# A change to a kernel

A Trainium2 kernel in Tile. Each change is traced through the code before it is run; then its result is given, and at the end why.

## The inputs

From the reference program:

~~~python
D_MODEL = 1024
BATCH = 1
SEQ = 4096
DEPTH = 1
DEC_BATCH = 1
DEC_SEQ = 1024
PAST_LEN = 128
N_MEM = 256
HEAD_DIM = 64
D_HY = 384
N_ATT_HEADS = 6
D_ATT = N_ATT_HEADS * HEAD_DIM
N_MEM_HEADS = 4
D_MEM = N_MEM_HEADS * HEAD_DIM
D_MIX = D_HY + D_ATT + D_MEM
D_IN = 3 * D_HY + 3 * D_ATT + D_MEM + D_MIX
FILTER_BANDS = 16
FILTER_EMB = 1 + 2 * FILTER_BANDS
FILTER_HIDDEN = 64
DECAY_TARGET = 1e-2
FAST_DECAY_PCT = 0.3
SLOW_DECAY_PCT = 1.5
DILATED_CONFIGS = ((128, 1), (512, 4), (2048, 16))
N_BUCKETS = 32
MAX_DISTANCE = 1024
RMS_EPS = 1e-6
NEG_INF = -1e30
kernel_name = 'hymba_hyena_dilated_memxattn_encoder'
_drawn_inputs = setup_inputs
def setup_inputs(seed: int = 0) -> dict:
    key = jax.random.key(seed)
    ks = jax.random.split(key, 24)
    f32 = jnp.float32
    nrm = lambda k, shape, s: jax.random.normal(k, shape, f32) * s
    gain = lambda k, shape: 1.0 + 0.02 * jax.random.normal(k, shape, f32)
    return {
        'x_prompt': jax.random.normal(ks[0], (BATCH, SEQ, D_MODEL), f32),
        'x_sample': jax.random.normal(ks[1], (DEC_BATCH, DEC_SEQ, D_MODEL), f32),
        'mem_prompt': jax.random.normal(ks[2], (BATCH, N_MEM, D_MODEL), f32),
        'mem_sample': jax.random.normal(ks[3], (DEC_BATCH, N_MEM, D_MODEL), f32),
        'norm_in': gain(ks[4], (DEPTH, D_MODEL)),
        'w_in': nrm(ks[5], (DEPTH, D_MODEL, D_IN), D_MODEL ** -0.5),
        'hy_conv_w': nrm(ks[6], (DEPTH, 3, 3 * D_HY), 3 ** -0.5),
        'hy_conv_b': nrm(ks[7], (DEPTH, 3 * D_HY), 0.02),
        'hy_filt_w1': nrm(ks[8], (DEPTH, FILTER_EMB, FILTER_HIDDEN), FILTER_EMB ** -0.5),
        'hy_filt_b1': nrm(ks[9], (DEPTH, FILTER_HIDDEN), 0.02),
        'hy_filt_freq': gain(ks[10], (DEPTH, FILTER_HIDDEN)),
        'hy_filt_w2': nrm(ks[11], (DEPTH, FILTER_HIDDEN, FILTER_HIDDEN), FILTER_HIDDEN ** -0.5),
        'hy_filt_b2': nrm(ks[12], (DEPTH, FILTER_HIDDEN), 0.02),
        'hy_filt_w3': nrm(ks[13], (DEPTH, FILTER_HIDDEN, 2 * D_HY), FILTER_HIDDEN ** -0.5),
        'hy_skip': nrm(ks[14], (DEPTH, D_HY), 1.0),
        'att_q_norm': gain(ks[15], (DEPTH, HEAD_DIM)),
        'att_k_norm': gain(ks[16], (DEPTH, HEAD_DIM)),
        'mem_norm': gain(ks[17], (DEPTH, D_MODEL)),
        'w_mem_kv': nrm(ks[18], (DEPTH, D_MODEL, 2 * D_MEM), D_MODEL ** -0.5),
        'mem_q_norm': gain(ks[19], (DEPTH, HEAD_DIM)),
        'mem_k_norm': gain(ks[20], (DEPTH, HEAD_DIM)),
        'w_out': nrm(ks[21], (DEPTH, D_MIX, D_MODEL), D_MIX ** -0.5),
        'rel_bias': nrm(ks[22], (N_BUCKETS, N_ATT_HEADS), 0.1),
    }
def setup_inputs(seed=0):
    import zlib
    import numpy as np
    out = dict(_drawn_inputs(seed))
    spreads = {}
    factors = {'norm_in': 3.165,
     'hy_conv_b': 3.739,
     'hy_filt_b1': 4.713,
     'hy_filt_freq': 6.913,
     'hy_filt_b2': 4.14,
     'att_q_norm': 49.01,
     'att_k_norm': 38.614,
     'mem_norm': 21.779,
     'mem_q_norm': 22.235,
     'mem_k_norm': 22.53,
     'rel_bias': 64.0}
    for name, (base, spread) in spreads.items():
        noise = np.random.default_rng([zlib.crc32(name.encode()), seed]).standard_normal(out[name].shape)
        drawn = base * np.exp(spread * noise) if base else spread * noise
        out[name] = __import__('jax').numpy.asarray(drawn.astype(out[name].dtype))
    for name, factor in factors.items():
        out[name] = (out[name] * factor).astype(out[name].dtype)
    return out
~~~

## The kernel

This version passes the check below. Parts that the changes do not touch are left out, as marked.

~~~python
import math
from contextlib import ExitStack
import numpy as np
import concourse.bass as bass
import concourse.tile as tile
from concourse import mybir
from concourse._compat import with_exitstack
from concourse.bass_isa import ReduceOp
from concourse.masks import make_identity
F32 = mybir.dt.float32
F32R = mybir.dt.float32r
F16 = mybir.dt.float16
I32 = mybir.dt.int32
AF = mybir.ActivationFunctionType
ALU = mybir.AluOpType
AX = mybir.AxisListType
PSUM = bass.MemoryType.PSUM
DRAM = bass.MemoryType.DRAM
P = 128
DM = 1024
KC = DM // P
DH = 384
H = 6
HM = 4
E = 64
NMEM = 256
EPS = 1e-6
NEG = -1e30
CONFIGS = ((128, 1), (512, 4), (2048, 16))
C_QH, C_QL, C_MQ, C_K = 0, 768, 1152, 1664
ROW = C_K + 768
E1 = E + 1
VH = H * E1
VW = VH + DH
YW = VH + H
N1 = 128
TWO_PI = 2.0 * math.pi
MAGIC = 12582912.0
def _split16(a):
    a = np.asarray(a, np.float64)
    hi = a.astype(np.float16)
    lo = (a - hi.astype(np.float64)).astype(np.float16)
    return hi, lo
def shape_constants(L):
    f32 = np.float32
    N = 2 * L
    NB = N // N1
# ... lines 48 to 59 left out
    def w_of(k1):
        ph = -TWO_PI * ((np.outer(n2, k2) / NB) % 1.0 + ((n2[:, None] * k1) % N) / N)
        return np.cos(ph), np.sin(ph)
    def real_of(k1):
        wr, wi = w_of(k1)
        return np.block([[wr, wi], [-wi, wr]]), np.block([[wr.T, -wi.T], [wi.T, wr.T]]) * 0.5
    q = P // (2 * NB)
    G = -(-K1 // q)
# ... lines 68 to 94 left out
def common_constants():
# ... lines 96 to 108 left out
    c["delta"] = np.ascontiguousarray(np.tile(np.abs(lin)[None, :], (P, 1)))
# ... lines 110 to 120 left out
    c["mask"] = np.tile(np.where(np.abs(rel) <= 64, 0.0, NEG).astype(np.float32)[None], (H, 1))
# ... lines 122 to 124 left out
IDLE_F, K_F, C_FFN = 50000, 2.6, 1800
K_C, IDLE_1, IDLE_2, IDLE_3, IDLE_M = 1.35, (34000, 28000), (9000, 16000), 18000, 60000
K_A, IDLE_A, GATE_IDLE = 0.77, 35000, 0
LAG_I, WS_BUFS = 7, 6
MIX, K_Q = 0.3, 0.77
AHEAD = 2
GP = 6000000
PREP_AT = 0, 2, 4, 6
def weave(tc, *streams):
    live = [[g, 0.0, p] for g, p in streams]
    while live:
        s = min(live, key=lambda v: v[1])
        tc.cur_priority = s[2]
        try:
            s[1] += next(s[0])
        except StopIteration:
            live.remove(s)
        s[2] = tc.cur_priority
def scaled(gen, k):
    for cost in gen:
        yield cost * (k() if callable(k) else k)
def pipe(n, *stages):
    for t in range(n + max(lag for lag, _ in stages)):
        for lag, stage in stages:
            if 0 <= t - lag < n:
                yield from stage(t - lag)
class Layer:
    def __init__(self, ctx, tc, x, out, seqs):
        self.tc, self.nc = tc, tc.nc
        self.x, self.out, self.seqs = x, out, seqs
        self.const = ctx.enter_context(tc.tile_pool(name="const", bufs=1))
        self.dram = ctx.enter_context(tc.tile_pool(name="dram", bufs=1, space=DRAM))
        self.hts, self.rows, self.vrows = {}, {}, {}
        self.yc, self.ym, self.gt = {}, {}, {}
        self.s_d, self.x0_d, self.as_d, self.bs, self.cv = {}, {}, {}, {}, {}
        self.kmT, self.vm, self.rn = {}, {}, {}
    def ld(self, out, in_):
        self.nc.sync.dma_start(out=out, in_=in_)
    def st(self, out, in_):
        self.nc.sync.dma_start(out=out, in_=in_)
    def rsqrt(self, pool, v, n, tag):
        nc = self.nc
        y = pool.tile([P, n], F32, tag=tag + "y", name="rs_y")
        t = pool.tile([P, n], F32, tag=tag + "t", name="rs_t")
        nc.vector.reciprocal(t, v)
        nc.scalar.activation(out=y, in_=t, func=AF.Sqrt)
        nc.vector.tensor_tensor(out=t, in0=y, in1=y, op=ALU.mult)
        nc.vector.scalar_tensor_tensor(out=t, in0=t, scalar=-0.5, in1=v, op0=ALU.mult, op1=ALU.mult)
        nc.vector.scalar_tensor_tensor(out=y, in0=t, scalar=1.5, in1=y, op0=ALU.add, op1=ALU.mult)
        return y
    def pow2(self, out, m):
        self.nc.vector.tensor_single_scalar(
            out=out.bitcast(I32), in_=m.bitcast(I32), scalar=0x7F800000, op=ALU.bitwise_and
        )
    def wsplit(self, pool, parts, S, gain=None, tag="ws", bufs=3):
        nc = self.nc
        n = len(parts)
        ws = []
        a = pool.tile([P, 4, 4], F32, tag=tag + "a", name="wsa", bufs=2)
        for j, (src, _, _) in enumerate(parts):
            w = pool.tile([P, KC, P], F32, tag=tag, name="ws", bufs=bufs)
            self.ld(w, src)
            if gain is not None:
                nc.gpsimd.tensor_tensor(out=w, in0=w, in1=gain.unsqueeze(2).to_broadcast([P, KC, P]), op=ALU.mult)
            nc.vector.tensor_reduce(
                out=a[:, 0, j:j + 1], in_=w, axis=AX.XY, op=ALU.max, apply_absolute_value=True
            )
            ws.append(w)
        nc.gpsimd.partition_all_reduce(a[:, 1, :n], a[:, 0, :n], P, ReduceOp.max)
        nc.vector.tensor_scalar_max(a[:, 1, :n], a[:, 1, :n], 1e-30)
        self.pow2(a[:, 2, :n], a[:, 1, :n])
        nc.vector.tensor_scalar_mul(S, a[:, 2, :n], 1.0 / 16.0)
        nc.vector.reciprocal(a[:, 3, :n], S)
        for j, (_, dhi, dlo) in enumerate(parts):
            w = ws[j]
            nc.scalar.activation(out=dhi, in_=w, func=AF.Identity, scale=a[:, 3, j:j + 1])
            for k in range(0, KC, 4):
                nc.vector.scalar_tensor_tensor(
                    out=dlo[:, k:k + 4], in0=w[:, k:k + 4], scalar=a[:, 3, j:j + 1], in1=dhi[:, k:k + 4],
                    op0=ALU.mult, op1=ALU.subtract,
                )
    def wparts(self, src, cols, dst):
        return [
            (src[:, c:c + P].rearrange("(k p) n -> p k n", p=P), dst[:, :, 0, d * P:(d + 1) * P],
             dst[:, :, 1, d * P:(d + 1) * P])
            for d, c in cols
        ]
    def mm3(self, out, lh, ll, rh, rl, n, pick_l, pick_r, cols=512):
        nc = self.nc
        for k in range(n):
            nc.tensor.matmul(out, pick_l(lh, k), pick_r(rh, k), start=(k == 0), stop=False)
            nc.tensor.matmul(out, pick_l(lh, k), pick_r(rl, k), start=False, stop=False)
            nc.tensor.matmul(out, pick_l(ll, k), pick_r(rh, k), start=False, stop=(k == n - 1))
            yield 3 * 0.425 * cols
    def setup(self):
        nc, c, x = self.nc, self.const, self.x
        self.ident = c.tile([P, P], F32, name="ident")
        make_identity(nc, self.ident)
        self.ident16 = c.tile([P, P], F16, name="ident16")
        nc.vector.tensor_copy(self.ident16, self.ident)
        self.ones = c.tile([P, P], F32, name="ones")
        nc.vector.memset(self.ones, 1.0)
        self.g_in = c.tile([P, KC], F32, name="g_in")
        self.ld(self.g_in, x["norm_in"][0].rearrange("(k p) -> p k", p=P))
        self.cinv = {}
        for i, (off, L) in enumerate(self.seqs):
            self.kmT[i] = c.tile([P, 2 * HM, NMEM], F16, name=f"kmT{i}")
            self.vm[i] = c.tile([P, 2, HM * E1 + HM * E], F16, name=f"vm{i}")
            self.rows[i] = self.dram.tile([L, ROW], F16, name=f"rows{i}")
            self.vrows[i] = self.dram.tile([L, VW], F16, name=f"vrows{i}")
            self.s_d[i] = self.dram.tile([3, P, L], F32, name=f"s_d{i}")
            self.x0_d[i] = self.dram.tile([3, P, L], F32, name=f"x0_d{i}")
            self.cv[i] = self.dram.tile([3, P, L], F32, name=f"cv{i}")
            NB = 2 * L // N1
            G = -(-65 // (P // (2 * NB)))
            self.as_d[i] = self.dram.tile([P, NB, 768], F16, name=f"as_d{i}")
            self.as_d[i, "k"] = self.dram.tile([P, NB, 768], F16, name=f"as_k{i}")
            self.bs[i] = self.dram.tile([P, G, 768], F16, name=f"bs{i}")
            self.yc[i] = [self.dram.tile([L, YW], F32, name=f"yc{i}_{j}") for j in range(3)]
            self.ym[i] = self.dram.tile([L, 256], F32, name=f"ym{i}")
            self.gt[i] = [self.dram.tile([P, KC, 512], F32, name=f"gt{i}_{b}") for b in range(L // 512)]
            for b in range(L // 512):
                self.hts[i, b] = self.dram.tile([P, 4, 16, P], F16, name=f"hts{i}_{b}")
    def setup_late(self):
        nc, c, x = self.nc, self.const, self.x
        self.g_mem = c.tile([P, KC], F32, name="g_mem")
        self.ld(self.g_mem, x["mem_norm"][0].rearrange("(k p) -> p k", p=P))
        self.S_v = c.tile([P, H], F32, name="S_v")
        self.S_mem = c.tile([P, 4], F32, name="S_mem")
        gains = c.tile([P, 4, E], F32, name="gains")
        for i, nm in enumerate(("att_q_norm", "att_k_norm", "mem_q_norm", "mem_k_norm")):
            self.ld(gains[:, i], x[nm][0].partition_broadcast(P))
        self.gk = c.tile([P, 2, E], F32, name="gk")
        nc.vector.tensor_tensor(out=self.gk, in0=gains[:, 0:4:2], in1=gains[:, 1:4:2], op=ALU.mult)
        a = c.tile([P, 2, 4], F32, name="gsc")
        for i in range(2):
            nc.vector.tensor_reduce(
                out=a[:, i, 0:1], in_=self.gk[:, i], axis=AX.X, op=ALU.max, apply_absolute_value=True
            )
        nc.vector.tensor_scalar_max(a[:, :, 0:1], a[:, :, 0:1], 1e-30)
        self.pow2(a[:, :, 1:2], a[:, :, 0:1])
        nc.vector.reciprocal(a[:, :, 2:3], a[:, :, 1:2])
        for i in range(2):
            nc.vector.tensor_scalar_mul(self.gk[:, i], self.gk[:, i], a[:, i, 2:3])
        self.lsc = c.tile([P, 2, 3], F32, name="lsc")
        nc.vector.tensor_scalar_mul(self.lsc[:, :, 0:1], a[:, :, 1:2], E ** -0.5)
        nc.vector.tensor_scalar_mul(self.lsc[:, :, 1:2], a[:, :, 2:3], E ** 0.5)
        nc.vector.tensor_scalar_mul(self.lsc[:, :, 2:3], a[:, :, 1:2], -(E ** -0.5))
        self.dft = c.tile([P, 4, P], F16, name="dft")
        self.ld(self.dft, x["dft"].rearrange("p (a b) -> p a b", a=4))
        for i in range(len(self.seqs)):
            self.cinv[i] = c.tile([P, 2, 64], F16, name=f"cinv{i}")
            self.ld(self.cinv[i], x[f"cinv{i}"].rearrange("p (a b) -> p a b", a=2))
    def norm_rows(self, pool, srcs, batch):
        nc = self.nc
        xts = []
        for src in srcs:
            xts.append(pool.tile([P, DM], F32, tag="xt", name="xt", bufs=4))
            self.ld(xts[-1], src)
        for t0 in range(0, len(srcs), batch):
            v = pool.tile([P, batch], F32, tag=f"nv{batch}", name="nv", bufs=2)
            xns = []
            for t in range(batch):
                xn = pool.tile([P, DM], F32, tag="xn", name="xn", bufs=4)
                nc.scalar.activation(out=xn, in_=xts[t0 + t], func=AF.Square, accum_out=v[:, t:t + 1])
                xns.append(xn.bitcast(F16))
            nc.vector.tensor_scalar(out=v, in0=v, scalar1=1.0 / DM, scalar2=EPS, op0=ALU.mult, op1=ALU.add)
            r = self.rsqrt(pool, v, batch, f"n{batch}")
            for t, xn in enumerate(xns):
                xt = xts[t0 + t]
                nc.scalar.activation(out=xn[:, :DM], in_=xt, func=AF.Identity, scale=r[:, t:t + 1])
                nc.vector.scalar_tensor_tensor(
                    out=xn[:, DM:], in0=xt, scalar=r[:, t:t + 1], in1=xn[:, :DM], op0=ALU.mult, op1=ALU.subtract
                )
                yield xn
    def prep_block(self, pool, i, b, hT, batch):
        srcs = [self.x[f"x{i}"][t * P:(t + 1) * P, :] for t in range(4 * b, 4 * b + 4)]
        for t, xn in enumerate(self.norm_rows(pool, srcs, batch)):
            self.nc.sync.dma_start_transpose(out=hT[:, t], in_=xn)
            if t == 3:
                self.st(self.hts[i, b], hT)
            yield
    def qkv_weights(self, pool, wpool):
        nc = self.nc
        self.hA = [pool.tile([P, 16, P], F16, tag=f"r{j}", name=f"hA{j}", bufs=1) for j in range(3)]
        self.wA = [
            pool.tile([P, KC, 2, w], F16, tag=f"w{j}", name=f"wA{j}", bufs=1) for j, w in enumerate((512, 512, 384))
        ]
        self.mem23 = pool
        win = self.x["w_in"][0]
        src_cols = (
            [1152 + P * j for j in range(3)] + [2304 + P * j for j in range(2)]
            + [1536 + P * j for j in range(3)] + [1920 + P * j for j in range(3)]
        )
        S = self.const.tile([P, 11], F32, name="S_w")
        self.S2 = self.const.tile([P, 16], F32, name="S2")
        self.Sr = Sr = self.const.tile([P, 16], F32, name="Sr")
        for js, wA in zip(((0, 1, 2, 3), (4, 5, 6, 7), (8, 9, 10)), self.wA):
            parts = self.wparts(win, [(d, src_cols[j]) for d, j in enumerate(js)], wA)
            self.wsplit(wpool, parts, S[:, js[0]:js[-1] + 1], self.g_in, bufs=4)
            for j in js:
                dst = Sr[:, 2 * j:2 * j + 2] if j < 8 else self.S_v[:, 2 * j - 16:2 * j - 14]
                nc.vector.tensor_copy(dst, S[:, j:j + 1].to_broadcast([P, 2]))
        nc.vector.scalar_tensor_tensor(out=self.S2, in0=Sr, scalar=1.0 / E, in1=Sr, op0=ALU.mult, op1=ALU.mult)
    def qkv(self, pool, ps, extra):
        nc = self.nc
        S2, Sr = self.S2, self.Sr
        tiles = [(i, b) for i, (off, L) in enumerate(self.seqs) for b in range(L // P)]
        starts = (0, 512, 1024)
        zss, hs = {}, {}
        def load(n):
            i, b = tiles[n]
            hs[n] = self.hA[n % 3]
            self.ld(hs[n], self.hts[i, b // 4][:, b % 4])
        def products(n, gi):
            c0, wA = starts[gi], self.wA[gi]
            w, h = wA.shape[3], hs[n]
            if gi == 0:
                if n + 1 < len(tiles):
                    load(n + 1)
                zss[n] = pool.tile([P, 1024], F32, tag="zs", name="zs", bufs=2)
            z = ps.tile([P, 512], F32, tag="d", name="z", bufs=2)
            yield from self.mm3(
                z[:, :w], 0, 1, 0, 1, KC, lambda a, k: h[:, KC * a + k, :], lambda a, k: wA[:, k, a, :], w
            )
            if c0 < 1024:
                nc.scalar.activation(out=zss[n][:, c0:c0 + w], in_=z[:, :w], func=AF.Copy)
            else:
                self.v_rows(pool, tiles[n], z)
            if gi == 1:
                self.qk_rows(pool, tiles[n], zss.pop(n))
        load(0)
        end = len(tiles) - 2
        for n in range(end):
            if n >= len(tiles) // 2:
                self.tc.cur_priority += 100000
                next(extra, None)
                self.tc.cur_priority -= 100000
            for gi in range(3):
                yield from products(n, gi)
            self.row_done(tiles[n])
        for gi in range(3):
            for n in range(end, len(tiles)):
                yield from products(n, gi)
            self.gate_fetch(gi)
        for t in tiles[end:]:
            self.row_done(t)
    def row_done(self, t):
        if (t[1] + 1) * P == self.seqs[t[0]][1]:
            self.done.add(t[0])
    def v_rows(self, pool, t, zv):
        nc = self.nc
        i, b = t
        vr = pool.tile([P, VW], F16, tag="vr", name="vr", bufs=2)
        vh = vr[:, :VH].rearrange("p (h e) -> p h e", e=E + 1)
        vz = zv[:, :DH].rearrange("p (h e) -> p h e", e=E)
        nc.gpsimd.memset(vh[:, :, E:E + 1], 1.0)
        nc.scalar.activation(out=vh[:, :, 0:E], in_=vz, func=AF.Copy)
        nc.vector.tensor_tensor(
            out=vr[:, VH:].rearrange("p (h e) -> p h e", e=E), in0=vz, in1=vh[:, :, 0:E], op=ALU.subtract
        )
        self.st(self.vrows[i][b * P:(b + 1) * P, :], vr)
    def qk_rows(self, pool, t, zs):
        nc = self.nc
        i, b = t
        S2, Sr = self.S2, self.Sr
        sq = pool.tile([P, 1024], F32, tag="sq", name="sq", bufs=1)
        nc.gpsimd.tensor_tensor(out=sq, in0=zs, in1=zs, op=ALU.mult)
        v = pool.tile([P, 16], F32, tag="hv", name="hv", bufs=2)
        nc.vector.reduce_sum(out=v, in_=sq.rearrange("p (h e) -> p h e", e=E), axis=AX.X)
        nc.vector.tensor_tensor(out=v, in0=v, in1=S2, op=ALU.mult)
        nc.vector.tensor_scalar_add(v, v, EPS)
        r = self.rsqrt(pool, v, 16, "h")
        nc.vector.tensor_tensor(out=r, in0=r, in1=Sr, op=ALU.mult)
        qn = zs.rearrange("p (h e) -> p h e", e=E)
        nc.vector.tensor_tensor(out=qn, in0=qn, in1=r.unsqueeze(2).to_broadcast([P, 16, E]), op=ALU.mult)
        nc.gpsimd.tensor_tensor(
            out=qn[:, 10:16], in0=qn[:, 10:16],
            in1=self.gk[:, 0].unsqueeze(1).to_broadcast([P, 6, E]), op=ALU.mult,
        )
        rw = pool.tile([P, ROW], F16, tag="rw", name="rw", bufs=2)
        rqh = rw[:, C_QH:C_QL].rearrange("p (h a e) -> p h a e", a=2, e=E)
        rql = rw[:, C_QL:C_MQ].rearrange("p (h e) -> p h e", e=E)
        rm = rw[:, C_MQ:C_K].rearrange("p (h a e) -> p h a e", a=2, e=E)
        rk = rw[:, C_K:ROW].rearrange("p (h b e) -> p h b e", b=4, e=E)
        kn = qn[:, 10:16].rearrange("p (h b) e -> p h b e", b=2)
        for a in range(2):
            nc.scalar.activation(out=rqh[:, :, a, :], in_=qn[:, 0:6], func=AF.Copy)
        nc.vector.tensor_tensor(out=rql, in0=qn[:, 0:6], in1=rqh[:, :, 0, :], op=ALU.subtract)
        nc.scalar.activation(out=rm[:, :, 0, :], in_=qn[:, 6:10], func=AF.Copy)
        nc.vector.tensor_tensor(out=rm[:, :, 1, :], in0=qn[:, 6:10], in1=rm[:, :, 0, :], op=ALU.subtract)
        nc.scalar.activation(out=rk[:, :, 0:4:3, :], in_=kn, func=AF.Copy)
        nc.gpsimd.tensor_tensor(out=rk[:, :, 1:3, :], in0=kn, in1=rk[:, :, 0:4:3, :], op=ALU.subtract)
        self.st(self.rows[i][b * P:(b + 1) * P, :], rw)
    def memory_kv(self, pool, ps):
        nc, x = self.nc, self.x
        wm = pool.tile([P, KC, 2, 512], F16, name="wm", bufs=1)
        S = self.S_mem
        for j in (0, 2):
            self.wsplit(
                pool, self.wparts(x["w_mem_kv"][0], [(j + d, (j + d) * P) for d in range(2)], wm), S[:, j:j + 2],
                self.g_mem,
            )
        Sr = pool.tile([P, 2, 4], F32, name="Srm", bufs=1)
        for j in range(2):
            nc.vector.tensor_copy(Sr[:, 0, 2 * j:2 * j + 2], S[:, j:j + 1].to_broadcast([P, 2]))
        nc.vector.scalar_tensor_tensor(out=Sr[:, 1], in0=Sr[:, 0], scalar=1.0 / E, in1=Sr[:, 0], op0=ALU.mult, op1=ALU.mult)
        self.S_vm = self.const.tile([P, HM], F32, name="S_vm")
        for j in range(2):
            nc.vector.tensor_copy(self.S_vm[:, 2 * j:2 * j + 2], S[:, 2 + j:3 + j].to_broadcast([P, 2]))
        todo = [(i, b) for i in range(len(self.seqs)) for b in range(2)]
        hTs = []
        for xn in self.norm_rows(pool, [x[f"mem{i}"][b * P:(b + 1) * P, :] for i, b in todo], 4):
            hT = pool.tile([P, 16, P], F16, tag="hT", name="hT", bufs=4)
            nc.sync.dma_start_transpose(out=hT, in_=xn)
            hTs.append(hT)
        yield IDLE_M
        for n, (i, b) in enumerate(todo):
            hT = hTs[n]
            z = ps.tile([P, 512], F32, tag="e", name="z", bufs=2)
            yield from self.mm3(z, 0, 1, 0, 1, KC, lambda a, k: hT[:, KC * a + k, :], lambda a, k: wm[:, k, a, :])
            sq = pool.tile([P, 256], F32, tag="sq", name="sq", bufs=1)
            nc.scalar.activation(out=sq[:, 0:256], in_=z[:, :256], func=AF.Square)
            v = pool.tile([P, 4], F32, tag="mv", name="mv", bufs=2)
            nc.vector.reduce_sum(out=v, in_=sq[:, 0:256].rearrange("p (h e) -> p h e", e=E), axis=AX.X)
            nc.vector.tensor_tensor(out=v, in0=v, in1=Sr[:, 1], op=ALU.mult)
            nc.vector.tensor_scalar_add(v, v, EPS)
            r = self.rsqrt(pool, v, 4, "m")
            nc.vector.tensor_tensor(out=r, in0=r, in1=Sr[:, 0], op=ALU.mult)
            kn = pool.tile([P, 4, E], F32, tag="kn", name="kn", bufs=1)
            nc.vector.tensor_tensor(
                out=kn, in0=z[:, :256].rearrange("p (h e) -> p h e", e=E),
                in1=r.unsqueeze(2).to_broadcast([P, 4, E]), op=ALU.mult,
            )
            nc.vector.tensor_tensor(
                out=kn, in0=kn, in1=self.gk[:, 1].unsqueeze(1).to_broadcast([P, 4, E]), op=ALU.mult
            )
            rw = pool.tile([P, 2, HM, 2, E], F16, tag="mrw", name="mrw", bufs=1)
            for a in range(2):
                nc.scalar.activation(out=rw[:, 0, :, a, :], in_=kn, func=AF.Copy)
            for a in range(2):
                nc.vector.tensor_tensor(out=rw[:, 1, :, a, :], in0=kn, in1=rw[:, 0, :, a, :], op=ALU.subtract)
            nc.sync.dma_start_transpose(
                out=self.kmT[i][:, :, b * P:(b + 1) * P], in_=rw.rearrange("p a h b e -> p (a h b e)")
            )
            vh = self.vm[i][:, b, :HM * E1].rearrange("p (h e) -> p h e", e=E1)
            vz = z[:, 256:512].rearrange("p (h e) -> p h e", e=E)
            nc.gpsimd.memset(vh[:, :, E:E1], 1.0)
            nc.scalar.activation(out=vh[:, :, 0:E], in_=vz, func=AF.Copy)
            nc.vector.tensor_tensor(
                out=self.vm[i][:, b, HM * E1:].rearrange("p (h e) -> p h e", e=E), in0=vz, in1=vh[:, :, 0:E],
                op=ALU.subtract,
            )
            yield 0
    def bias_tables(self, pool, ps):
        nc, x, c = self.nc, self.x, self.const
        oh = pool.tile([32, 3, 3 * P], F32, name="oh", bufs=1)
        self.ld(oh, x["onehot"].rearrange("p (a b) -> p a b", a=3))
        rb = pool.tile([32, H], F32, name="rb", bufs=1)
        self.ld(rb, x["rel_bias"])
        mask = pool.tile([H, 3 * P], F32, name="mask", bufs=1)
        self.ld(mask, x["mask"])
        yield 6000
        self.tab_d = self.dram.tile([3, H, P * 384], F32, name="tab_d")
        for cf in range(3):
            e = ps.tile([P, 512], F32, tag="e", name="e", bufs=2)
            nc.tensor.matmul(e[:H, :384], rb, oh[:, cf, :], start=True, stop=True)
            t = pool.tile([H, 384], F32, tag="tb", name="tb", bufs=3)
            nc.vector.scalar_tensor_tensor(
                out=t, in0=e[:H, :384], scalar=self.lsc[:H, 0, 1:2], in1=mask, op0=ALU.mult, op1=ALU.add
            )
            self.st(self.tab_d[cf].rearrange("h (p x) -> h p x", x=384), t.unsqueeze(1).to_broadcast([H, P, 384]))
            yield 700
    def hyena_filter(self, pool, psf):
        nc, x = self.nc, self.x
        small = pool.tile([P, 5], F32, name="fsm", bufs=1)
        for j, nm in enumerate(("hy_filt_b1", "hy_filt_freq", "hy_filt_b2")):
            for a in range(2):
                self.ld(small[64 * a:64 * a + 64, j:j + 1], x[nm][0].unsqueeze(1))
        nc.vector.tensor_tensor(out=small[:, 3:4], in0=small[:, 0:1], in1=small[:, 1:2], op=ALU.mult)
        nc.vector.tensor_tensor(out=small[:, 4:5], in0=small[:, 2:3], in1=small[:, 1:2], op=ALU.mult)
        w1 = pool.tile([66, P], F32, name="fw1", bufs=1)
        w2 = pool.tile([P, P], F32, name="fw2", bufs=1)
        nc.vector.memset(w1, 0.0)
        nc.vector.memset(w2, 0.0)
        for a in range(2):
            self.ld(w1[33 * a:33 * a + 33, 64 * a:64 * a + 64], x["hy_filt_w1"][0])
            self.ld(w2[64 * a:64 * a + 64, 64 * a:64 * a + 64], x["hy_filt_w2"][0])
        w3 = pool.tile([P, DH], F32, tag="kt", name="fw3", bufs=2)
        for a in range(2):
            self.ld(w3[64 * a:64 * a + 64, :], x["hy_filt_w3"][0][:, a * DH:(a + 1) * DH])
        m = pool.tile([P, 6], F32, name="fm", bufs=1)
        nc.vector.tensor_reduce(out=m[:, 0:1], in_=w3, axis=AX.X, op=ALU.max, apply_absolute_value=True)
        nc.gpsimd.partition_all_reduce(m[:, 1:2], m[:, 0:1], P, ReduceOp.max)
        nc.vector.tensor_scalar_max(m[:, 1:2], m[:, 1:2], 1e-18)
        self.pow2(m[:, 2:3], m[:, 1:2])
        nc.vector.tensor_scalar_mul(m[:, 2:3], m[:, 2:3], 1.0 / 16.0)
        nc.vector.reciprocal(m[:, 3:4], m[:, 2:3])
        w3s = pool.tile([P, 2, DH], F16, name="fw3s", bufs=1)
# ... lines 524 to 529 left out
        delta = pool.tile([P, DH], F32, tag="kt", name="delta", bufs=2)
        self.ld(delta, x["delta"])
        yield from self.filter_time(pool, psf, small, w1, w2, w3s, delta, m)
    def filter_time(self, pool, psf, small, w1, w2, w3s, delta, m):
        nc, x = self.nc, self.x
        hid, dec, step, ksum = {}, {}, {}, {}
        for i, (off, L) in enumerate(self.seqs):
            hid[i] = pool.tile([P, L], F32, name=f"hid{i}", bufs=1)
            tneg = pool.tile([P, 2], F32, name=f"tneg{i}", bufs=1)
            self.ld(tneg, x[f"tneg{i}"])
            dec[i] = pool.tile([P, DH], F32, name=f"dec{i}", bufs=1)
            nc.scalar.activation(out=dec[i], in_=delta, func=AF.Exp, scale=tneg[:, 0:1])
            step[i] = pool.tile([P, DH], F32, name=f"step{i}", bufs=1)
            nc.scalar.activation(out=step[i], in_=delta, func=AF.Exp, scale=tneg[:, 1:2])
            ksum[i] = pool.tile([P, DH], F32, name=f"ksum{i}", bufs=1)
        bd = [pool.tile([P, 2, 8, P], F16, name=f"bd{j}", bufs=1) for j in range(2)]
        for j in range(2):
            nc.gpsimd.memset(bd[j], 0.0)
        def sin_layer(dst, src_ps, frb):
            a = pool.tile([P, 512], F32, tag="fa", name="fa", bufs=2)
            r = pool.tile([P, 512], F32, tag="fr", name="fr", bufs=2)
# ... lines 551 to 563 left out
        def first(n):
            i, b = blocks[n]
            ft = pool.tile([66, 512], F32, tag="ft", name="ft", bufs=2)
            self.ld(ft, x[f"feats{i}"][:, b * 512:(b + 1) * 512])
            p1 = psf.tile([P, 512], F32, tag="e", name="p1", bufs=2)
            nc.tensor.matmul(p1, w1, ft, start=True, stop=True)
            yield C_FFN
            h1s[n] = pool.tile([P, 512], F32, tag="h1", name="h1", bufs=3)
            sin_layer(h1s[n], p1, small[:, 3:4])
        def second(n):
            i, b = blocks[n]
            p2 = psf.tile([P, 512], F32, tag="f", name="p2", bufs=3)
            nc.tensor.matmul(p2, w2, h1s.pop(n), start=True, stop=True)
            yield C_FFN
            sin_layer(hid[i][:, b * 512:(b + 1) * 512], p2, small[:, 4:5])
# ... lines 579 to 600 left out
        def taps(n):
# ... lines 602 to 605 left out
            f = psf.tile([P, 512], F32, tag="e", name="f", bufs=2)
# ... lines 607 to 610 left out
            kt = pool.tile([P, DH], F32, tag="kt", name="kt", bufs=2)
            nc.vector.tensor_tensor(out=kt, in0=f[:, :DH], in1=dec[i], op=ALU.mult)
            nc.gpsimd.tensor_tensor(out=dec[i], in0=dec[i], in1=step[i], op=ALU.mult)
            ks = kss[n] = pool.tile([P, 2, DH], F16, tag="ks", name="ks", bufs=3)
# ... lines 615 to 621 left out
        def stage1(n):
            i, n2 = cols[n]
            if n2 % 4 == 0:
                avs[0] = pool.tile([P, 4, 2, DH], F16, tag="fav", name="fav", bufs=1)
            av, ks = avs[0], kss.pop(n)
            a1 = psf.tile([P, 512], F32, tag="f", name="a1", bufs=3)
# ... lines 628 to 637 left out
        for i in range(len(self.seqs)):
            kn = psf.tile([P, 512], F32, tag="e", name="kn", bufs=2)
            nc.tensor.matmul(kn[:, :DH], self.ones, ksum[i], start=True, stop=True)
            yield 650
            v = pool.tile([P, DH], F32, tag="kt", name="kv", bufs=2)
            nc.vector.tensor_scalar(out=v, in0=kn[:, :DH], scalar1=m[:, 4:5], scalar2=None, op0=ALU.add)
            self.rn[i] = self.const.tile([P, DH], F32, name=f"rn{i}")
            nc.vector.tensor_scalar_mul(self.rn[i], self.rsqrt(pool, v, DH, "kr"), 128.0 / 16.0)
    def groups_of(self, i):
        NB = 2 * self.seqs[i][1] // N1
        return NB, P // (2 * NB)
    def load_stage(self, pool, i, src, g0, n, tag, nb, bufs=2):
        nc = self.nc
        NB, q = self.groups_of(i)
        if q == 1:
            t = pool.tile([P, nb, 768], F16, tag=tag, name=tag, bufs=bufs)
# ... lines 654 to 657 left out
        t = pool.tile([P, nb, 768], F16, tag=tag, name=tag, bufs=bufs)
# ... lines 659 to 676 left out
    def batches(self, i, nb):
        NB, q = self.groups_of(i)
        if q > 1:
            return [(g, min(nb, 17 - g)) for g in range(0, 17, nb)]
        return [(0, 1)] + [(g, min(nb, 64 - g)) for g in range(1, 64, nb)] + [(64, 1)]
    def hyena_weights(self, pool, wpool):
        nc, x = self.nc, self.x
        wh = pool.tile([P, KC, 2, 1152], F16, name="wh", bufs=1)
        cw = pool.tile([P, 9, 3], F32, name="cw", bufs=1)
        cb = pool.tile([P, 9], F32, name="cb", bufs=1)
        self.hy = wh, cw, cb
        for js in ((0,), (3, 6), (1, 4, 7), (2, 5, 8)):
            sh = pool.tile([P, len(js)], F32, name=f"Sh{js[0]}", bufs=1)
            self.wsplit(wpool, self.wparts(x["w_in"][0], [(j, j * P) for j in js], wh), sh, self.g_in, bufs=WS_BUFS)
            if js[0] == 0:
                for j in range(3):
                    self.ld(cw[:, :, j], x["hy_conv_w"][0][j].rearrange("(c p) -> p c", p=P))
                self.ld(cb, x["hy_conv_b"][0].rearrange("(c p) -> p c", p=P))
            for n, j in enumerate(js):
                nc.vector.tensor_scalar_mul(cw[:, j], cw[:, j], sh[:, n:n + 1])
            yield
    def hyena_proj(self, pool, ps):
        nc = self.nc
        tail = pool.tile([P, 9, 2], F32, name="tail", bufs=1)
        self.smax = {}
        blocks = [(i, b) for i, (off, L) in enumerate(self.seqs) for b in range(L // 512)]
        def load(n, batch=1):
            hT = pool.tile([P, 4, 16, P], F16, tag="hB", name="hB", bufs=2)
            return hT, self.prep_block(pool, *blocks[n], hT, batch)
        self.tc.cur_priority -= 1500000
        with self.pool("p1w", side="right") as wpool:
            ws = self.hyena_weights(pool, wpool)
            nxt, prep = load(0, 4)
            for _ in prep:
# ... lines 711 to 716 left out
        for n, (i, b) in enumerate(blocks):
            L = self.seqs[i][1]
            nb = L // 512
            if b == 0:
                self.smax[i] = self.const.tile([P, 3, nb], F32, name=f"smax{i}")
# ... lines 722 to 728 left out
            for c in range(3):
                us = []
                for g in range(3):
# ... lines 732 to 734 left out
                    z = ps.tile([P, 512], F32, tag="d", name="zh", bufs=2)
# ... lines 736 to 740 left out
                    zb = pool.tile([P, 516], F32, tag="zb", name="zb", bufs=2)
# ... lines 742 to 750 left out
                    u = pool.tile([P, 514], F32, tag=f"u{g}", name="u", bufs=1)
# ... lines 752 to 768 left out
    def att_tiles(self):
        out = []
        for i, (off, L) in enumerate(self.seqs):
            for cf, (win, dil) in enumerate(CONFIGS):
                n = L // dil
                if n == 64:
# ... lines 775 to 786 left out
    def load_group(self, pool, g):
# ... lines 788 to 791 left out
        qT = g["qT"] = pool.tile([P, 9, 256], F16, tag="qT", name="qT", bufs=AHEAD + 1)
# ... lines 793 to 795 left out
        kT = pool.tile([P, 6, 384], F16, tag="kT", name="kT", bufs=AHEAD + 1)
        nk = g["k1"] - g["k0"]
        v = pool.tile([P, 3, VW], F16, tag="v", name="v", bufs=2)
# ... lines 799 to 804 left out
        else:
# ... lines 806 to 811 left out
            g["chunks"] = {s: j for j, s in enumerate(cuts)}
            full = [j for j, (s, e) in enumerate(zip(cuts, ends)) if e - s == 128]
            part = [j for j, (s, e) in enumerate(zip(cuts, ends)) if e - s != 128]
            if full:
                f0, nf = full[0], len(full)
# ... lines 817 to 824 left out
    def work_list(self):
        def spread(a, b, start=0.0):
            keyed = [(n / len(a), 0, n, g) for n, g in enumerate(a)]
            keyed += [(start + (1.0 - start) * (n + 0.5) / len(b), 1, n, g) for n, g in enumerate(b)]
            return [v[3] for v in sorted(keyed, key=lambda v: v[:3])]
        groups = self.att_tiles()
        out = []
        for i, (off, L) in enumerate(self.seqs):
            mine = [g for g in groups if g["seq"] == i]
            mine = spread(mine, [dict(seq=i, mem=True, q0=256 * b, nq=256) for b in range(L // 256)])
            out = spread(out, mine, MIX) if out else mine
        return out
    def attention(self, pool, ps):
        nc = self.nc
        zero = pool.tile([P, 256], F32, name="zero", bufs=1)
# ... lines 840 to 848 left out
        tiles = [(gi, t) for gi, g in enumerate(groups) for t in range(g["nq"] // P)]
        state = {}
        def scores(n):
# ... lines 852 to 880 left out
            pt = st["pt"] = pool.tile([P, H, 256], F32, tag="pt", name="pt", bufs=4)
            st["y"] = pool.tile([P, YW], F32, tag="y", name="y", bufs=4)
            mx = st["mx"] = pool.tile([P, H], F32, tag="mx", name="mx", bufs=4)
            qs = slice(t * P, (t + 1) * P)
            for heads in units:
                s = ps.tile([P, 2, 256], F32, tag="e", name="s", bufs=2)
# ... lines 887 to 907 left out
        def exps(n):
            st = state[n]
            nh, y, pt, W = st["H"], st["y"], st["pt"], st["W"]
            nc.vector.tensor_scalar_mul(y[:, VH:VH + nh], st["mx"][:, :nh], -1.0)
            for h in range(nh):
                nc.scalar.activation(out=pt[:, h, :W], in_=pt[:, h, :W], func=AF.Exp, bias=y[:, VH + h:VH + h + 1])
                yield 0
        def turns(n):
# ... lines 916 to 918 left out
            for pr in range(st["H"] // 2):
                tt = ps.tile([P, 2, 2, P], F32, tag="f", name="tt", bufs=3)
# ... lines 921 to 923 left out
                th = pool.tile([P, 2, 2, P], F16, tag="th", name="th", bufs=4)
                tl = pool.tile([P, 2, 2, P], F16, tag="tl", name="tl", bufs=4)
# ... lines 926 to 937 left out
        def values(n):
# ... lines 939 to 941 left out
            yp = ps.tile([P, 512], F32, tag="g", name="yp", bufs=1)
# ... lines 943 to 967 left out
    def attended(self, pool, st, yp):
        nc = self.nc
        g, q0, y = st["g"], st["q0"], st["y"]
        if st["mem"]:
            sm = pool.tile([P, HM], F32, tag="sm", name="sm", bufs=3)
# ... lines 973 to 988 left out
    def gate_prep(self, pool):
        self.wgd = self.dram.tile([P, 8, KC * 2 * P], F16, name="wgd")
        self.Sg = self.const.tile([P, 8], F32, name="Sg")
        for j in range(8):
            w = pool.tile([P, KC, 2, P], F16, tag="wgp", name="wgp", bufs=1)
            self.wsplit(pool, self.wparts(self.x["w_in"][0], [(0, 2560 + j * P)], w), self.Sg[:, j:j + 1], self.g_in, tag="gws", bufs=1)
            self.st(self.wgd[:, j, :], w.rearrange("p k a n -> p (k a n)"))
            yield
    def gate_fetch(self, step):
# ... lines 998 to 1000 left out
        def chunks(*where):
            for j, tag in where:
                w = self.wg[j] = pool.tile([P, KC, 2, P], F16, tag=tag, name="wg", bufs=1)
                self.ld(w, self.wgd[:, j, :].rearrange("p (k a n) -> p k a n", k=KC, a=2))
# ... lines 1005 to 1007 left out
        if step < 2:
            self.hG.append(pool.tile([P, 4, 16, P], F16, tag=f"w{step}", name="hG", bufs=1))
            self.gate_block(step)
        else:
            chunks((2, "r0"), (3, "r1"), (4, "r2"))
            w = pool.tile([P, 3, KC, 2, P], F16, tag="w2", name="wg", bufs=1)
# ... lines 1014 to 1017 left out
    def gate_block(self, n):
        i, b = [(i, b) for i, (off, L) in enumerate(self.seqs) for b in range(L // 512)][n]
        self.ld(self.hG[n % 2], self.hts[i, b])
        return self.hG[n % 2]
    def gates(self, pool, ps):
# ... lines 1023 to 1026 left out
        for n, (i, b) in enumerate(blocks):
# ... lines 1028 to 1030 left out
            for j in range(8):
                z = ps.tile([P, 512], F32, tag="d", name="zg", bufs=2)
# ... lines 1033 to 1037 left out
                o = pool.tile([P, 512], F32, tag="go", name="go", bufs=3)
                nc.scalar.activation(out=o, in_=z, func=AF.Identity, scale=Sg[:, j:j + 1])
                self.st(self.gt[i][b][:, j, :], o)
    def long_conv(self, ps, i):
        nc, x = self.nc, self.x
        L = self.seqs[i][1]
        NB, q = self.groups_of(i)
        nb = L // 512
        m = self.const.tile([P, 3, 4], F32, name=f"lm{i}")
# ... lines 1047 to 1052 left out
        with self.pool("pc1") as sub:
            s16 = sub.tile([P, 3, 2 * L], F16, name="s16", bufs=1)
            for t0 in range(0, L, 1024):
                for c in range(3):
                    sv = s16[:, c].rearrange("p (a l) -> p a l", a=2)
                    t = sub.tile([P, 1024], F32, tag="sl", name="sl", bufs=2)
# ... lines 1059 to 1071 left out
        with self.pool("pc3") as sub:
            big = sub.tile([P, 3, L], F32, name="big", bufs=1)
            yield from self.conv_stage3(sub, ps, i, big, m)
    def conv_stage1(self, pool, ps, i, s16):
        nc = self.nc
        L = self.seqs[i][1]
# ... lines 1078 to 1080 left out
        def turn(n2):
            tp = ps.tile([P, 1024], F16, tag="f", name="tp", bufs=3)
            for c in range(3):
                nc.tensor.transpose(tp[:, c * P:(c + 1) * P], views[c][:, n2, :], self.ident16)
            yield 180
            tss[n2] = pool.tile([P, DH], F16, tag="ts", name="ts", bufs=3)
            nc.scalar.activation(out=tss[n2], in_=tp[:, :DH], func=AF.Copy)
        def stage1(n2):
            if n2 % 4 == 0:
                avs[0] = pool.tile([P, 4, 2, DH], F16, tag="av", name="av", bufs=2)
            av, ts = avs[0], tss.pop(n2)
            a1 = ps.tile([P, 512], F32, tag="e", name="a1", bufs=2)
            nc.tensor.matmul(a1[:, :DH], self.dft[:, 2, :], ts, start=True, stop=False)
            nc.tensor.matmul(a1[:, :DH], self.dft[:, 3, :], ts, start=False, stop=True)
            yield 330
            nc.scalar.activation(out=av[:, n2 % 4, 0], in_=a1[:, :DH], func=AF.Copy)
            nc.vector.tensor_tensor(out=av[:, n2 % 4, 1], in0=a1[:, :DH], in1=av[:, n2 % 4, 0], op=ALU.subtract)
            if n2 % 4 == 3:
                self.st(self.as_d[i][:, n2 - 3:n2 + 1, :], av.rearrange("p n a c -> p n (a c)"))
        yield from pipe(NB, (2, stage1), (0, turn))
    def conv_stage2(self, pool, ps, i):
        nc, x = self.nc, self.x
        NB, q = self.groups_of(i)
        PASSES = ((0, 0), (0, 1), (1, 0))
# ... lines 1105 to 1109 left out
        def load(nb):
            g0, n = batches[nb]
            w = loaded[nb] = {}
            w["k"] = self.load_stage(pool, i, self.as_d[i, "k"], g0, n, "fk2", 4)
            w["x"] = self.load_stage(pool, i, self.as_d[i], g0, n, "fa2", 4)
            w["m"] = pool.tile([P, 4, 2, 2, P], F16, tag="mt", name="mt", bufs=3)
            self.ld(w["m"][:, :n], x[f"mats{i}"][g0:g0 + n].rearrange("g p (m a b) -> p g m a b", m=2, a=2))
        load(0)
        def spectrum(g):
# ... lines 1119 to 1123 left out
            kt = kts[g] = pool.tile([P, 2, DH], F32, tag="kt", name="kt", bufs=3)
            kp = ps.tile([P, 512], F32, tag="e", name="kp", bufs=2)
# ... lines 1126 to 1137 left out
        def product(g):
# ... lines 1139 to 1141 left out
            xp = ps.tile([P, 512], F32, tag="f", name="xp", bufs=3)
# ... lines 1143 to 1148 left out
            t = [pool.tile([P, DH], F32, tag=f"p{v}", name="p", bufs=2) for v in range(2)]
# ... lines 1150 to 1157 left out
            yy = yys[g] = pool.tile([P, 2, DH], F16, tag="yy", name="yy", bufs=LAG_I)
            nc.scalar.activation(out=yy[:, 0], in_=t[0], func=AF.Copy)
            nc.gpsimd.tensor_tensor(out=yy[:, 1], in0=t[0], in1=yy[:, 0], op=ALU.subtract)
        def inverse(g):
# ... lines 1162 to 1164 left out
            if j == 0:
                w["o"] = pool.tile([P, 4, 2, DH], F16, tag="bo", name="bo", bufs=2)
            bo = w["o"]
            bp = ps.tile([P, 512], F32, tag="e", name="bp", bufs=2)
# ... lines 1169 to 1176 left out
    def conv_stage3(self, pool, ps, i, out, m):
        nc = self.nc
        L = self.seqs[i][1]
# ... lines 1180 to 1182 left out
        def load(n0):
            bt = pool.tile([P, nbat, 768], F16, tag="bt", name="bt", bufs=2)
# ... lines 1185 to 1198 left out
        for n0 in range(0, NB, nbat):
# ... lines 1200 to 1202 left out
            for c in range(3):
                o = ps.tile([P, nbat, 64], F32, tag="f", name="o", bufs=3)
# ... lines 1205 to 1216 left out
    def out_weights(self, pool, wpool):
        nc, x = self.nc, self.x
        self.wo = wo = pool.tile([P, KC, 2, DM], F32R, name="wo", bufs=1)
        for k in range(KC):
            w = wpool.tile([P, DM], F32, tag="wos", name="wos", bufs=2)
            self.ld(w, x["w_out"][0][k * P:(k + 1) * P, :])
            nc.scalar.activation(out=wo[:, k, 0], in_=w, func=AF.Copy)
            nc.vector.tensor_tensor(out=wo[:, k, 1], in0=w, in1=wo[:, k, 0].bitcast(F32), op=ALU.subtract)
    def output(self, lpool, rpool, ps):
        nc, x, wo = self.nc, self.x, self.wo
        skip = lpool.tile([P, 3], F32, name="skip", bufs=1)
        self.ld(skip, x["hy_skip"][0].rearrange("(c p) -> p c", p=P))
        B = 256
        blocks = [(i, b) for i, (off, L) in enumerate(self.seqs) for b in range(L // B)]
        def hy(n):
# ... lines 1232 to 1235 left out
            for nm, d in (("hc", self.cv[i]), ("hs", self.s_d[i]), ("hx", self.x0_d[i])):
                t = pool.tile([P, 3, B], F32, tag=nm, name=nm, bufs=1)
                self.ld(t, d[:, :, sl].rearrange("c p l -> p c l"))
                ld3.append(t)
            g = pool.tile([P, KC, B], F32, tag="gg", name="gg", bufs=1)
# ... lines 1241 to 1249 left out
            mx = pool.tile([P, 3, B], F32, tag="mxh", name="mxh", bufs=1)
            nc.gpsimd.tensor_tensor(out=mx, in0=cvt, in1=g[:, 0:3], op=ALU.mult)
            return g, mx
        def merge(n, t):
# ... lines 1254 to 1256 left out
            y3 = pool.tile([P, 3, YW], F32, tag="y3", name="y3", bufs=2)
            for j in range(3):
                self.ld(y3[:, j], self.yc[i][j][t0:t0 + P])
            ya = pool.tile([P, 640], F32, tag="ya", name="ya", bufs=2)
            self.ld(ya[:, DH:640], self.ym[i][t0:t0 + P])
            xr = pool.tile([P, DM], F32, tag="xr", name="xr", bufs=2)
            self.ld(xr, x[f"x{i}"][t0:t0 + P, :])
            w = pool.tile([P, 3, H], F32, tag="mw", name="mw", bufs=2)
            d = pool.tile([P, 3, H], F32, tag="md", name="md", bufs=2)
# ... lines 1266 to 1297 left out
        def mixed(k):
# ... lines 1299 to 1302 left out
            hi = rpool.tile([P, KC, P], F32R, tag="mhi", name="mhi", bufs=2)
            lo = rpool.tile([P, KC, P], F32R, tag="mlo", name="mlo", bufs=2)
            mm = rpool.tile([P, 5, P], F32, tag="mm", name="mm", bufs=2)
            for c0, nchunk in ((0, 4), (4, 1)):
                tp = ps.tile([P, 4, P], F32, tag="f", name="ot", bufs=3)
# ... lines 1308 to 1318 left out
        for k, (n, t) in enumerate(todo):
# ... lines 1320 to 1325 left out
            for hf in range(2):
# ... lines 1327 to 1330 left out
                o = ps.tile([P, 512], F32, tag="d", name="oo", bufs=2)
# ... lines 1332 to 1340 left out
    def load_tables(self, pool):
        nc = self.nc
        self.tab = []
        for cf in range(3):
            t = pool.tile([P, H, 256], F32, name=f"tab{cf}", bufs=1)
# ... lines 1346 to 1351 left out
        bm = pool.tile([P, P], F32, name="bm", bufs=1)
        self.ld(bm, self.x["bmask"])
        self.tabp = pool.tile([P, H, P], F32, name="tabp", bufs=1)
# ... lines 1355 to 1357 left out
    def pool(self, name, space=None, side=None):
        kw = {"space": space} if space is not None else {}
        return self.tc.tile_pool(name=name, bufs=1, side=side, reuse_waits="tile", **kw)
    def run(self):
        with self.tc.manual_schedule(engines={mybir.EngineType.PE}):
            self.phases()
    def phases(self):
# ... lines 1365 to 1368 left out
        def sub(gen, side=None):
            with self.pool("sub", side=side) as pool:
                yield from gen(pool)
        with self.pool("ps", PSUM) as ps:
            with self.pool("p1") as pool:
                def filters():
                    yield IDLE_F
                    self.setup_late()
                    yield from scaled(sub(lambda p: self.hyena_filter(p, ps), "right"), K_F)
                    yield from scaled(sub(lambda p: self.bias_tables(p, ps), "right"), K_F)
# ... lines 1379 to 1381 left out
            def dense():
                with self.pool("p2a", side="right") as wpool:
                    with self.pool("p2w", side="right") as tpool:
                        self.qkv_weights(wpool, tpool)
                    tc.cur_priority = 5 * step
                    with self.pool("p2", side="right") as pool:
                        yield from self.qkv(pool, ps, self.gate_prep(wpool))
                    tc.cur_priority = 8 * step
                    self.gating = True
                    with self.pool("p3g", side="right") as pool:
                        yield from self.gates(pool, ps)
            def side():
                for i in range(last + 1):
                    yield from scaled(self.long_conv(ps, i), K_C)
                yield from sub(lambda p: self.memory_kv(p, ps))
                tc.cur_priority = 6 * step
                with self.pool("p3") as pool:
                    yield from scaled(self.attention(pool, ps), lambda: K_A if self.gating else K_Q)
            weave(tc, (dense(), 3 * step), (side(), 4 * step))
            tc.cur_priority = 9 * step
            with self.pool("p4w") as wpool:
                with self.pool("p4s") as tpool:
                    self.out_weights(wpool, tpool)
                with self.pool("p4l") as lpool, self.pool("p4r", side="right") as rpool:
                    for _ in self.output(lpool, rpool, ps):
                        pass
@with_exitstack
def tile_layer(ctx: ExitStack, tc: tile.TileContext, x, out, seqs):
    Layer(ctx, tc, x, out, seqs).run()
_SEQS = ((0, 4096), (4096, 1024))
_PARAMS = [
# ... lines 1413 to 1416 left out
def device_inputs(inputs, seqs, xs, mems):
    arrays = {n: np.ascontiguousarray(inputs[n]) for n in _PARAMS}
    arrays.update(common_constants())
    for i, (off, L) in enumerate(seqs):
        arrays[f"x{i}"] = np.ascontiguousarray(np.asarray(inputs[xs[i]]).reshape(L, DM))
        arrays[f"mem{i}"] = np.ascontiguousarray(np.asarray(inputs[mems[i]]).reshape(NMEM, DM))
        for k, v in shape_constants(L).items():
            arrays[f"{k}{i}"] = v
    return {k: np.ascontiguousarray(v) for k, v in arrays.items()}
def kernel(**inputs):
# ... lines 1427 to 1432 left out
    for name, a in arrays.items():
        feed[f"in_{name}"] = a
        aps[name] = nc.dram_tensor(f"in_{name}", a.shape, mybir.dt.from_np(a.dtype), kind="ExternalInput").ap()
    outs = [nc.dram_tensor(f"out_{i}", (L, DM), F32, kind="ExternalOutput").ap() for i, (_, L) in enumerate(seqs)]
# ... lines 1437 to 1443 left out
~~~

## The check

Each version is built for the chip and then run in the instruction-level simulator with its race detector on. The run must end, and the outputs must be finite and agree with the reference within bounds. A version can fail by a data race, a semaphore race, a deadlock, NaN or inf, wrong values, a read of memory that it has not written, or a refusal by the build. The simulator fills memory that was never written with NaN and refuses most reads of bytes that still belong to an earlier tile. Tile gives a tile its slot at its first write; tiles of one tag take their slots in the order in which the code first writes them, while other ready work may be reordered; a deadlock over slots is found when the kernel is built.

## Change 1, to the kernel above

~~~diff
--- before.py
+++ after.py
@@ -321,7 +321,7 @@
         self.Sr = Sr = self.const.tile([P, 16], F32, name="Sr")
         for js, wA in zip(((0, 1, 2, 3), (4, 5, 6, 7), (8, 9, 10)), self.wA):
             parts = self.wparts(win, [(d, src_cols[j]) for d, j in enumerate(js)], wA)
-            self.wsplit(wpool, parts, S[:, js[0]:js[-1] + 1], self.g_in, bufs=4)
+            self.wsplit(wpool, parts, S[:, js[0]:js[-1] + 1], self.g_in, bufs=3)
             for j in js:
                 dst = Sr[:, 2 * j:2 * j + 2] if j < 8 else self.S_v[:, 2 * j - 16:2 * j - 14]
                 nc.vector.tensor_copy(dst, S[:, j:j + 1].to_broadcast([P, 2]))
~~~

### Trace

1. The diff has one hunk, in `qkv_weights`. The call `self.wsplit(wpool, parts, S[:, js[0]:js[-1] + 1], self.g_in, bufs=4)` becomes `bufs=3`. It alters the slot count of tag `ws` in the pool named "p2w" (`wpool` here). Each tile is `[P, KC, P]` F32, which is 8 × 128 × 4 = 4096 bytes per partition. No PSUM bank, semaphore, shape or index is altered, and the destinations `wA` and `S` stay as they were. Tag `wsa` keeps its own `bufs=2`.

2. Space. The tag shrinks from 4 × 4096 = 16384 to 3 × 4096 = 12288 bytes per partition. The pool needs less than before, so no space refusal follows from this hunk.

3. Which calls use this value? The loop is `for js, wA in zip(((0, 1, 2, 3), (4, 5, 6, 7), (8, 9, 10)), self.wA)`, and `wparts` returns one part per entry of `js`. So `n = len(parts)` is 4, then 4, then 3. The other callers are separate: `memory_kv` passes two parts with the default `bufs=3`, `hyena_weights` passes at most three parts with `WS_BUFS` = 6, and `gate_prep` passes one part with `bufs=1`. Those all have n no greater than the slot count.

4. How long does each `ws` tile live within one call? The first loop runs `w = pool.tile([P, KC, P], F32, tag=tag, name="ws", bufs=bufs)`, then `self.ld(w, src)`, the gain multiply on GpSimd in place, the reduce into `a[:, 0, j:j + 1]`, and `ws.append(w)`. The second loop runs `w = ws[j]`, then `nc.scalar.activation(out=dhi, in_=w, ...)` and two `scalar_tensor_tensor` reads, `w[:, 0:4]` and `w[:, 4:8]`. A tile is therefore finished only after its second-loop reads.

5. First call by hand, n = 4, three slots:
   - j = 0: the load is the first write of tile 0, which takes slot 0. Reduce writes `a[:, 0, 0:1]`.
   - j = 1: tile 1 takes slot 1. Reduce writes `a[:, 0, 1:2]`.
   - j = 2: tile 2 takes slot 2. Reduce writes `a[:, 0, 2:3]`.
   - j = 3: the load of tile 3 needs a fourth slot. Tag `ws` has three, so it must wait for one of tiles 0 to 2 to be released.

6. Question: can tile 0 be released before tile 3 is loaded? Its last readers are the second-loop instructions at j = 0, which take `scale=a[:, 3, j:j + 1]` and `scalar=a[:, 3, j:j + 1]`. That column is written by `nc.vector.reciprocal(a[:, 3, :n], S)`, one instruction over all four columns. `S` comes from `tensor_scalar_mul(S, a[:, 2, :n], 1.0 / 16.0)`, which comes from `pow2` on `a[:, 1, :n]`, which comes from `partition_all_reduce(a[:, 1, :n], a[:, 0, :n], P, ReduceOp.max)`. With n = 4 that reads `a[:, 0, 3:4]`, written by the reduce over tile 3. The chain closes: load of tile 3 → release of tile 0 → second-loop reads → reciprocal → all-reduce → reduce of tile 3 → load of tile 3.

7. Could column-wise tracking of `a` break the chain? No: the all-reduce, `pow2`, multiply and reciprocal are each a single instruction spanning `:n`, so column 0 cannot be finished without column 3. Could tile 1 or tile 2 be released instead? Their second-loop reads take `a[:, 3, 1:2]` and `a[:, 3, 2:3]` from that same reciprocal, so neither is freed earlier.

8. Could reordering help? Reordering moves only ready instructions, and nothing in this ring is ready. `run` uses `manual_schedule` for PE alone, and no PE instruction is in the ring. Priority set through `weave` chooses among ready work and frees no slot.

9. Could the tile be overwritten early, giving a race rather than a stall? Tile hands a slot over only after the earlier tile's accessors, and those second-loop accessors are traced on the handle held in `ws`. The outcome is a wait, not a clobber.

10. Remaining trips. The second call, `js` = (4, 5, 6, 7), has the same ring. The third, (8, 9, 10), has three parts for three slots and would be fine alone, but the first call comes earlier. The lines of `phases` left out do not enter: both ends of the ring lie in `wsplit`.

11. Weighing: the space change is harmless and no operand changed. The slot ring at the fourth `ws` tile of the first call holds on every schedule, independent of data and timing. The forecast is a deadlock over slots, found when the kernel is built.

Verdict before the run: it deadlocks (chance of passing: 2 in 100).

### Result

The version deadlocked.

~~~text
DeadlockException: Deadlock detected!
Tile ws_5910 (needed by I-5911, InstDMACopy from kernel.py::162) is waiting for a slot of tag 'ws' (without tag= or offset=, a tile's tag is its name) of pool 'p2w' (bufs=3); all of that tag's slots are held by ws_5898, ws_5902, ws_5906.
Tile wg_16214 (needed by I-16215, InstDMACopy from kernel.py::162) is waiting for a slot of tag 'r0' of pool 'p2a' (bufs=1); all of that tag's slots are held by hA0_5888.
Tile wg_16216 (needed by I-16217, InstDMACopy from kernel.py::162) is waiting for a slot of tag 'r1' of pool 'p2a' (bufs=1); all of that tag's slots are held by hA1_5889.
Tile wg_16218 (needed by I-16219, InstDMACopy from kernel.py::162) is waiting for a slot of tag 'r2' of pool 'p2a' (bufs=1); all of that tag's slots are held by hA2_5890.
If the tiles on a line above must be live at the same time, raise bufs= for their tag or give some of them another tag.
  line 1437, in kernel: with tile.TileContext(nc, schedule_with_timeline_sim=True) as tc:
~~~

## Trying a fix

Steps 5 to 7 found it: `ws_5910` is the fourth tile of the first call in pool 'p2w' (bufs=3), with `ws_5898`, `ws_5902` and `ws_5906` held for the second loop. The `wg` lines likely only follow. The repair must hand `wsplit` at most three parts.

~~~diff
--- before.py
+++ after.py
@@ -322,5 +322,7 @@
         for js, wA in zip(((0, 1, 2, 3), (4, 5, 6, 7), (8, 9, 10)), self.wA):
             parts = self.wparts(win, [(d, src_cols[j]) for d, j in enumerate(js)], wA)
-            self.wsplit(wpool, parts, S[:, js[0]:js[-1] + 1], self.g_in, bufs=3)
+            for h in range(0, len(js), 2):
+                e = min(h + 2, len(js))
+                self.wsplit(wpool, parts[h:e], S[:, js[0] + h:js[0] + e], self.g_in, bufs=3)
             for j in js:
                 dst = Sr[:, 2 * j:2 * j + 2] if j < 8 else self.S_v[:, 2 * j - 16:2 * j - 14]
~~~

Calls now take two, two, two, two, two and one parts, so their shared reductions never need a tile beyond three slots. Each column's maximum, scale and destination stay as before, and `S` is covered from 0 to 10. The smaller call releases its tiles without later loads. New risks are the extra turns of `wsa` over two slots, which earlier calls free, and a shifted schedule exposing another fault; neither adds space, so passing is likely. Chance of passing: 92 in 100.

The patched version passed the check.

The pass confirms that the ring in `wsplit` is gone, and the `wg` waits with it; it was not run on a chip. The patch cures the fault, and three slots stay. It gives up one shared all-reduce per weight group: six calls replace three. "The repair must hand `wsplit` at most three parts" is too strict: scaling each part inside `wsplit` by its own column's reduction would also break the ring. No other printed call passes more parts than slots.

## Why change 1 failed

The rule, from the code of `wsplit` and the slot handover of Tile, is that a load may not wait for a slot when the last uses of every tile that holds one wait, directly or through other instructions, for that same load. Here the shared all-reduce between the two loops makes them wait. In the kernel before the change, `bufs=4` matched the largest group of four parts, so every load found a slot before the shared all-reduce.

On a chip. The build stops while the instructions are being ordered, so no program exists and nothing reaches a chip.

The trace in hindsight. Steps 5 and 6 decided it, and step 7 closes the escape through tiles 1 and 2. The counts hold: 8 × 128 × 4 = 4096 bytes, 16384 falling to 12288, parts 4, 4, 3, and `hyena_weights` at most three.

The result settles the doubts of steps 8 and 9: reordering did not free a slot, and the outcome was a wait. It also bears out step 10 in that left-out lines of `phases` played no part in the `ws` ring. The trace did not foresee the `r0`, `r1`, `r2` lines. The patched version passed with those tags untouched, so they were downstream of the `ws` ring and no second fault was hidden.

To carry over. When a change lowers `bufs` of a tag filled in one loop and drained in a second, compare the slots with the largest number of tiles held between the loops, and, if the tiles are more, check whether the last uses of all the tiles that hold slots depend, directly or through a chain, on a tile that has yet to be loaded. One instruction over the results of all the tiles is enough to make that so when those last uses need its output, directly or through a chain.
